# A change to a kernel

A Trainium2 kernel in raw Bass. Each change is traced through the code before it is run; then its result is given, and at the end why.

## The inputs

From the reference program:

~~~python
D_MODEL = 2048
BATCH = 1
SEQ = 256
DEPTH = 1
GRID_W = 64
CTX_LEN = 256
MIX_WIDTH = D_MODEL
DA_HEADS = 8
DA_QK_DIM = 64
DA_V_DIM = 2 * DA_QK_DIM
DA_WIDTH = DA_HEADS * DA_V_DIM
NA_HEADS = 8
NA_HEAD_DIM = 128
NA_WIDTH = NA_HEADS * NA_HEAD_DIM
NA_WIN_ROWS = 8
NA_WIN_COLS = 16
Q_BLOCK = 128
ROPE_BASE = 10000.0
NORM_EPS = 1e-6
SUBLN_EPS = 1e-5
IN_COLS = 4 * DA_WIDTH + 4 * NA_WIDTH
NA_OFF = 4 * DA_WIDTH
CHUNK = 64
D_MIX = D_MODEL
D_CONV = D_MIX // 2
D_MLSTM = D_MIX - D_CONV
CONV_K = 3
M_HEADS = 8
M_HEAD_DIM = D_MLSTM // M_HEADS
D_IN = 3 * D_CONV + 4 * D_MLSTM + 2 * M_HEADS
PEER_HEADS = 8
N_KEYS = 128
N_EXPERTS = N_KEYS * N_KEYS
PEER_TOPK = 16
PEER_QDIM = 256
PEER_HALF = PEER_QDIM // 2
PEER_BLOCK = 128
ALPHA = (2 * DEPTH) ** 0.25
BETA = (8 * DEPTH) ** -0.25
LN_EPS = 1e-5
_drawn_inputs = setup_inputs
def setup_inputs(seed=0):
    out = dict(first_inputs(seed))
    for name, value in second_inputs(seed + 1).items():
        if name != "x":
            out[name + "_2"] = value
    return out
def setup_inputs(seed=0):
    import zlib
    import numpy as np
    out = dict(_drawn_inputs(seed))
    spreads = {}
    factors = {'norm_g': 8.0,
     'b_mod': 3.572,
     'lam_q1': 8.0,
     'lam_k1': 8.0,
     'lam_q2': 3.851,
     'lam_k2': 8.0,
     'subln_g': 8.0,
     'rpb': 8.0,
     'ln_in_b_2': 4.67,
     'conv_b_2': 8.0,
     'mh_norm_g_2': 5.159,
     'ln1_b_2': 5.065,
     'ln2_b_2': 5.616}
    for name, (base, spread) in spreads.items():
        noise = np.random.default_rng([zlib.crc32(name.encode()), seed]).standard_normal(out[name].shape)
        drawn = base * np.exp(spread * noise) if base else spread * noise
        out[name] = __import__('jax').numpy.asarray(drawn.astype(out[name].dtype))
    for name, factor in factors.items():
        out[name] = (out[name] * factor).astype(out[name].dtype)
    return out
~~~

## The kernel

This version passes the check below. Parts that the changes do not touch are left out, as marked.

~~~python
import concourse.bass as bass
from concourse import mybir
from contextlib import ExitStack, contextmanager
T = 256
D = 2048
P = 128
KT = D // P
TT = T // P
WA = 1024
HEADS = 8
SLAB = 1024
LAMBDA_INIT = 0.2
MASKED = -1e30
ALPHA = 2 ** 0.25
N_KEYS = 128
# ... lines 16 to 19 left out
C_IDENT, C_ONES, C_TRI, C_IOTA = 0, 128, 256, 384
C_PERM, C_COS, C_SIN, C_NAMASK, C_EYE8 = 512, 640, 896, 1152, 1216
C_KEEP, C_ALL = 512, 1224
H_OFFSET = 212960
@contextmanager
def loop(eng, count, step=1):
    with eng.Fori(0, count // step) as i:
        yield i * step if step > 1 else i
def peer_block_kernel(nc, io):
    F, R = mybir.dt.float32, mybir.dt.float32r
# ... lines 30 to 32 left out
    X = mybir.AxisListType.X
    ds = bass.ds
# ... lines 35 to 38 left out
    def sem(name):
        used.append(nc.alloc_semaphore(name=name))
        return used[-1]
    def clear_last_stage(pool):
        for s in to_clear:
            pool.sem_clear(s)
    @contextmanager
    def stage():
        with nc.Block() as block:
            yield block
        for s in to_clear:
            nc.release_semaphore(s)
        to_clear[:] = used
        used.clear()
    with ctx:
# ... lines 54 to 61 left out
        multiplied = lasting_sem("multiplied")
# ... lines 63 to 65 left out
        def past(reg, n, scale=1):
            return n if reg is None else (reg if scale == 1 else reg * scale) + n
        def pairs(eng, before, body, items=2 * HEADS):
# ... lines 69 to 75 left out
        def wait_multiplied(eng, reg, n):
            eng.wait_ge(multiplied, halves(reg, n) + 4)
# ... lines 78 to 98 left out
        def round_slab(act, reg, m):
            raw_wait(act, (reg, m))
            for x, half in enumerate(HALVES):
                act.wait_ge(multiplied, halves(reg, m) + (x + 1))
                act.activation(w_hi[m % 2][:, half], raw[:, m % NRAW, half], ACT.Copy).then_inc(hi_ready, 1)
        def split_slab(dve, reg, m):
            for x, half in enumerate(HALVES):
                dve.wait_ge(hi_ready, halves(reg, m) + (x + 1))
                dve.tensor_tensor(w_lo[m % 2][:, half], raw[:, m % NRAW, half], w_hi[m % 2][:, half].bitcast(F),
                                  ALU.subtract).then_inc(lo_ready, 1)
# ... lines 109 to 134 left out
        PS = ctx.enter_context(nc.psum_tensor("PS", [P, 8, 512], F))
        cst = keep("cst", [P, C_KEEP])
        ident = cst[:, C_IDENT:C_IDENT + P]
        h_dram = nc.dram_tensor("h_dram", (P, TT, D), F, kind="Internal").ap()
        x_tok = io["x"].rearrange("(t p) d -> p t d", p=P)
        g_dram = nc.dram_tensor("g_dram", (N_KEYS * N_KEYS * T, 1), F, kind="Internal").ap()
        g_blank = g_dram.rearrange("(i n c) o -> i n (c o)", n=16, c=N_KEYS * T // 16)
        g_by_row = g_dram.rearrange("(i j t) o -> i j (t o)", j=N_KEYS, t=T)
        g_blanked = lasting_sem("g_blanked")
# ... lines 144 to 147 left out
        def bcast(row):
            return bass.AP(row.tensor, row.offset, [[0, P], [1, row.shape[-1]]])
# ... lines 150 to 171 left out
        base = {}
# ... lines 173 to 284 left out
        h_buf = nc.alloc_sbuf_tensor_at("h_buf", [P, TT, D], F, offset=H_OFFSET)
# ... lines 286 to 290 left out
        with ExitStack() as first:
            def buf(name, shape, dt=F, where=first):
                return where.enter_context(nc.sbuf_tensor(name, shape, dt))
# ... lines 294 to 309 left out
            def opening(q_sb, k_sb, v_sb, g_sb, at, ph):
# ... lines 311 to 360 left out
                with stage() as blk:
# ... lines 362 to 387 left out
                    def _(pool):
# ... lines 389 to 402 left out
                    def _(pe):
# ... lines 404 to 468 left out
                        for part, nt in ((0, 4), (1, 2)):
                            for c in range(2):
                                m1 = m0 + 20 + 16 * part + 8 * c
# ... lines 472 to 482 left out
                    def _(act):
# ... lines 484 to 556 left out
                        for part, dst, nt in ((0, v_sb, 4), (1, g_sb, 2)):
                            for c in range(2):
                                m1 = m0 + 20 + 16 * part + 8 * c
# ... lines 560 to 567 left out
                    def _(dve):
# ... lines 569 to 602 left out
                        def modulate(k):
# ... lines 604 to 611 left out
                            for w in range(2):
                                part = xT[:, k, w * T:(w + 1) * T]
# ... lines 614 to 645 left out
                        def rope(x):
                            is_key, n = TURNS[x]
                            src = staged_k[:, n % KB, :] if is_key else staged_q[:, n % 4, :]
                            dst = (k_sb if is_key else q_sb)[:, n, 0:T]
# ... lines 650 to 655 left out
                            dve.tensor_tensor(dst, roped[:, x % 2, 0, :], roped[:, x % 2, 1, :], ALU.add).then_inc(turned, 1)
                        dve.sem_inc(lo_ready, 2 * N_MOD)
# ... lines 658 to 677 left out
            def weigh_a(dve, step, g, mean, root):
                part = (1.0 - LAMBDA_INIT) ** 2
                if g == 0:
                    dve.tensor_scalar(ss[:, 1, :, :], ss[:, 0, :, :], 1.0 / P / part, 1e-5 / part, ALU.mult, ALU.add)\
                       .then_inc(mean, 1)
                if 1 <= g < 5:
                    g3 = o_b[:, (g - 1) // 2, (g - 1) % 2 * 512:((g - 1) % 2 + 1) * 512].rearrange("p (h c) -> p h c", c=P)
                    step(dve.tensor_tensor(g3, g3, sub_g[:, None, :].broadcast_to([P, 4, P]), ALU.mult))
                if g == 5:
                    dve.wait_ge(root, 1)
                    step(dve.reciprocal(ss[:, 2, :, :], ss[:, 0, :, :]))
                if 6 <= g < 6 + HEADS:
                    for t in range(TT):
                        at = slice((g - 6) * P, (g - 5) * P)
                        dve.scalar_tensor_tensor(o_a[:, t, at], o_a[:, t, at], ss[:, 2, g - 6, t:t + 1], o_b[:, t, at],
                                                 ALU.mult, ALU.mult)
            def mask_bias(dve, n):
                if n == 0:
# ... lines 696 to 705 stand in the diff
                        load_slabs(sp, src_b, m0, NRAW, N_WIN_B)
                        load_slabs(sp, src_out, base["out"], 0, NRAW)
# ... lines 708 to 731 stand in the diff
                                    if part == 3 and g % 2 == 0 and 0 <= gq < 4:
                                        act.wait_ge(gate_mm, gq + 1)
                                        act.activation(gate_b[:, gq * 512:(gq + 1) * 512], PS[:, 6 + gq % 2, :], ACT.Copy)\
                                           .then_inc(gate_out, 1)
                                wait_multiplied(act, None, m1 + 8)
                                for t in range(nt):
                                    i = act.activation(dst[:, t, c * 512:(c + 1) * 512], PS[:, 4 * ((c + 1) % 2) + t, :],
                                                       ACT.Copy if part == 2 else ACT.Silu)
                                i.then_inc(copied, 1)
# ... lines 741 to 935 stand in the diff
                                for i, x in enumerate(("sc_b", "at_b", "atT_b")))
                sm = buf("sm_b", [P, 2, 4], F, ph)
                names = ("head_in", "scores", "biased", "mx", "exps", "recips", "attnT", "attnT_sb", "pv", "o_out")
                head_in, scores, biased, mx, exps, recips, attnT, attnT_sb, pv, o_out = (
                    sem("b_" + x) for x in names)
                scale = float(P) ** -0.5
                with stage() as blk:
                    @blk.gpsimd
                    def _(pool):
                        clear_last_stage(pool)
                        def stage_head(reg, n):
                            pool.tensor_copy(qs[:, n % 2, :], q_sb[:, past(reg, n), :]).then_inc(head_in, 1)
                        pool.sem_inc(head_in, 1)
                        stage_head(None, 1)
                        with loop(pool, HEADS - 2, 2) as h:
                            for n in range(2, 4):
                                pool.wait_ge(scores, h * 2 + 2 * (n - 1))
                                stage_head(h, n)
                    @blk.tensor
                    def _(pe):
                        def score(reg, e):
                            w, t = e // 2 % 2, e % 2
                            first_head = reg is None and e < 2
                            if t == 0 and not first_head:
                                pe.wait_ge(head_in, past(reg, e // 2 + 1))
# ... lines 961 to 963 left out
                            pe.matmul(PS[:, t, :], q[:, w, t * P:(t + 1) * P], k_sb[:, past(reg, e // 2), :],
                                      start=True, stop=True).then_inc(scores, 1)
                        def start():
                            pe.sem_inc(o_out, 2)
                            score(None, 0)
                            score(None, 1)
                        def item(reg, e):
                            t = e % 2
                            pe.wait_ge(exps, past(reg, e + 1, 2))
                            for c in range(4):
                                last = pe.transpose(PS[:, 4 + t, c * P:(c + 1) * P], at_[:, t, c * P:(c + 1) * P], ident)
                            last.then_inc(attnT, 1)
                            if reg is not None or e + 2 < 2 * HEADS:
                                score(reg, e + 2)
                            pe.wait_ge(attnT_sb, past(reg, e + 1, 2))
                            pe.wait_ge(o_out, past(reg, e + 1, 2))
                            for c in range(4):
                                head = e // 2 * P
                                feats = slice(head, head + P) if reg is None else ds(reg * P + head, P)
                                last = pe.matmul(PS[:, 6 + t, 0:P], atT[:, t, c * P:(c + 1) * P], v_sb[:, c, feats],
                                                 start=(c == 0), stop=(c == 3))
                            last.then_inc(pv, 1)
                        pairs(pe, start, item)
                    @blk.vector
                    def _(dve):
                        def add_bias(reg, e):
                            t = e % 2
                            dve.wait_ge(scores, past(reg, e + 1, 2))
                            dve.scalar_tensor_tensor(sc[:, t, 0:T], PS[:, t, 0:T], scale, bias[:, t, past(reg, e // 2), :],
                                                     ALU.mult, ALU.add)
                            dve.tensor_scalar(sc[:, t, T:2 * T], PS[:, t, T:2 * T], scale, None, ALU.mult).then_inc(biased, 1)
                            dve.wait_ge(biased, past(reg, e + 1, 2))
                            dve.tensor_reduce(sm[:, t, 0:1], sc[:, t, :], X, ALU.max, negate=True).then_inc(mx, 1)
                        def item(reg, e):
                            t = e % 2
                            dve.wait_ge(exps, past(reg, e + 1, 2))
                            dve.wait_ge(o_out, past(reg, e + 1, 2))
                            dve.reciprocal(sm[:, t, 2:3], sm[:, t, 1:2]).then_inc(recips, 1)
                            if reg is not None or e + 2 < 2 * HEADS:
                                add_bias(reg, e + 2)
# ... lines 1004 to 1008 left out
                    def _(act):
                        act.preload_act_table(ACT.Exp)
                        def exponential(reg, e):
                            t = e % 2
                            act.wait_ge(mx, past(reg, e + 1, 2))
                            act.activation(at_[:, t, :], sc[:, t, :], ACT.Exp, bias=sm[:, t, 0:1],
                                           accum_out=sm[:, t, 1:2]).then_inc(exps, 1)
                        def head_out(reg, e):
                            t = e % 2
                            act.wait_ge(pv, past(reg, e + 1, 2))
                            act.wait_ge(recips, past(reg, e + 1, 2))
                            head = e // 2 * P
                            feats = slice(head, head + P) if reg is None else ds(reg * P + head, P)
                            act.activation(o_b[:, t, feats], PS[:, 6 + t, 0:P], ACT.Copy,
                                           scale=sm[:, t, 2:3]).then_inc(o_out, 1)
                        def item(reg, e):
                            t = e % 2
                            act.wait_ge(attnT, past(reg, e + 1, 2))
                            act.activation(atT[:, t, :], PS[:, 4 + t, :], ACT.Copy).then_inc(attnT_sb, 1)
                            if e:
                                head_out(reg, e - 1)
                            if reg is not None or e + 1 < 2 * HEADS:
                                exponential(reg, e + 1)
                        exponential(None, 0)
                        for e in range(2):
                            item(None, e)
                        with loop(act, HEADS - 2, 2) as h:
                            for e in range(2, 6):
                                item(h, e)
# ... lines 1038 to 1080 stand in the diff
                oc_lo = buf("oc_lo", [P, KT, T], R, ph)
                final_g = buf("final_g_b", [P, D], F, ph)
                xb = buf("xb", [P, TT, D], F, ph)
                tmp = buf("tmp1", [P, TT, 512], F, ph)
                junk = buf("junk1", [P, 512], F, ph)
                msq = buf("msq", [P, TT, 5], F, ph)
                tr, rnd, cp, ob_gated, xin, gated, resid, squared, asked, given, weighted, scaled, first_tile, padded = (
                    sem(x + "_1") for x in ("tr", "rnd", "cp", "ob_gated", "xin", "gated", "resid",
                                            "squared", "asked", "given", "weighted", "scaled", "first_tile", "padded"))
                m0 = base["out"]
                with stage() as blk:
                    @blk.sync
                    def _(sp):
                        load_slabs(sp, src_out, base["out"], NRAW, N_OUT)
                        load_slabs(sp, src_in2, base["in2"], 0, NRAW)
                    @blk.gpsimd
                    def _(pool):
                        clear_last_stage(pool)
                        pool.dma_start(xb[:, :, :], x_tok).then_inc(xin, 16)
                        pool.dma_start(final_g[:, :], bcast(io["final_g"])).then_inc(xin, 16)
                        pool.dma_start(lnc[:, :, :].rearrange("p a b -> p (a b)"), io["ln_cols"]).then_inc(xin, 16)
                        pool.wait_ge(g_blanked, 256)
                        pool.memset(msq[:, :, 4:5], 1e-6 * D).then_inc(padded, 1)
                    @blk.tensor
                    def _(pe):
                        both = [o_a, o_b]
                        def turn(b):
# ... lines 1108 to 1130 left out
                    def _(act):
                        def turned(b):
                            act.wait_ge(tr, b + 1)
                            act.activation(oc_hi[:, 2 * b:2 * b + 2, :], PS[:, b % 4, :].rearrange("p (k t) -> p k t", k=2),
                                           ACT.Copy).then_inc(rnd, 1)
                        for b in range(4):
                            turned(b)
                        def square(c, t, before):
                            act.wait_ge(resid, before + t + 1)
                            act.wait_ge(squared, before + t)
                            act.activation(junk[:, :], xb[:, t, c * 512:(c + 1) * 512], ACT.Square,
                                           accum_out=msq[:, t, c:c + 1]).then_inc(squared, 1)
                        def root(t):
# ... lines 1144 to 1164 left out
                    def _(dve):
                        step = chain(dve, "dve_out1")
                        def turned(b):
                            dve.wait_ge(rnd, b + 1)
                            s = slice(2 * b, 2 * b + 2)
                            dve.tensor_tensor(oc_lo[:, s, :], PS[:, b % 4, :].rearrange("p (k t) -> p k t", k=2),
                                              oc_hi[:, s, :].bitcast(F), ALU.subtract).then_inc(cp, 1)
# ... lines 1172 to 1185 left out
                        def weigh(c, tiles):
                            cs = slice(c * 512, (c + 1) * 512)
                            for t in tiles:
                                i = dve.tensor_tensor(h_buf[:, t, cs], xb[:, t, cs], final_g[:, cs], ALU.mult)
                            step(i)
# ... lines 1191 to 1266 left out
        ss = buf2("ss2", [P, 2, 3, P])
# ... lines 1268 to 1279 left out
        (z_tr, from_act, from_dve, head_hi, parted, par_in, wg_round, wg_split, gates_done, zeroed, acc_free, vo_free) = (
            sem(x + "_2") for x in ("z_tr", "from_act", "from_dve", "head_hi", "parted", "par_in", "wg_round", "wg_split",
                                    "gates_done", "zeroed", "acc_free", "vo_free"))
        (g_abs, g_exp, g_ln, g_dve, g_tr, g_rows, g_b, g_em, g_trb, g_col, o_gate, neg_made) = (
            sem(x + "_3") for x in ("g_abs", "g_exp", "g_ln", "g_dve", "g_tr", "g_rows", "g_b", "g_em", "g_trb", "g_col",
                                    "o_gate", "neg_made"))
# ... lines 1286 to 1291 left out
        m0 = base["in2"]
        mc = m0 + 64
        mo = base["out2"]
        scale = float(P) ** -0.5
        FINISH = list(range(9, 16)) + list(range(20, 29))
        OUT2 = [(c, g) for c in range(3) for g in range(4)] + [(c, g) for c in range(3) for g in range(4, 8)] + [(3, g) for g in range(8)]
        with stage() as blk:
            @blk.sync
            def _(sp):
                load_slabs(sp, src_in2, base["in2"], NRAW, N_WIN2)
                load_slabs(sp, src_out2, base["out2"], 0, NRAW)
                load_slabs(sp, src_out2, base["out2"], NRAW, N_OUT2)
                load_slabs(sp, src_wq, base["wq"], 0, NRAW)
            @blk.gpsimd
            def _(pool):
# ... lines 1307 to 1327 left out
            def _(pe):
# ... lines 1329 to 1373 left out
                def score(e):
# ... lines 1375 to 1494 left out
                def exponentials(e):
                    w = e % 2
                    act.wait_ge(tri, e + 1)
                    a0, a1 = colb[:, 0, 0, e:e + 1], colb[:, 1, 0, e:e + 1]
                    act.activation(ee[:, w, 0, :], ee[:, w, 0, :], ACT.Exp, bias=a0)
                    act.activation(ee[:, w, 1, :], PS[:, 2 + w, P:T], ACT.Exp, bias=a0)
                    act.activation(ee[:, w, 2, :], ee[:, w, 2, :], ACT.Exp, bias=a1).then_inc(exps, 1)
# ... lines 1502 to 1628 left out
                def weigh(e):
                    w = e % 2
                    dve.wait_ge(exps, e + 1)
                    if e >= 2:
                        dve.wait_ge(nums, e - 1)
                    dve.scalar_tensor_tensor(ss[:, w, :, :].rearrange("p b t -> p (b t)"), PS[:, w, 0:3 * P], scale,
                                             ee[:, w, :, :].rearrange("p b t -> p (b t)"), ALU.mult, ALU.mult).then_inc(wts, 1)
# ... lines 1636 to 1735 left out
        GB = 2
# ... lines 1737 to 1834 left out
                    def weigh(reg, n):
                        b = n // 2 % GB
                        pool.wait_ge(gelued, max(JW, n + 2) if reg is None else reg + (n + 2))
                        wait_multiplied(pool, None if reg is None else reg * 2, v0 + 2 * n - 16)
                        pool.wait_ge(g_in[b], past(reg, 16 * (n // (2 * GB) + 1), 8 // GB))
                        two = wt[:, n:n + 2, :] if reg is None else wt[:, ds(reg + n, 2), :]
                        pool.tensor_tensor(two, two, pick[:, b, :].rearrange("p (j t) -> p j t", j=2), ALU.mult)\
                            .then_inc(weighed, 2)
# ... lines 1843 to 1875 left out
                    def score(reg, n):
                        pe.wait_ge(q_free, n + 3 if reg is None else reg + (n + 3))
                        pe.wait_ge(s_free, n + 1 if reg is None else reg + (n + 1))
                        for t in range(TT):
                            last = pe.matmul(PS[:, 4 + n % 2, t * N_KEYS:(t + 1) * N_KEYS], qp[:, n % 2, t * P:(t + 1) * P],
                                             keys[:, n if reg is None else reg + n, :], start=True, stop=True)
                        last.then_inc(s_done, 1)
# ... lines 1883 to 2084 left out
                    def square(t, half):
                        return eq[:, t, half, :].rearrange("p (k a) -> p k a", k=TOPK)
# ... lines 2087 to 2283 left out
    rpb_e = np.stack([pad[:, :, 63 - j:127 - j] for j in range(64)], axis=1).reshape(HEADS, 64, 15 * 64)
    half = lambda o: np.concatenate([feature_slabs(w_in[:, o:o + 2 * WA]), token_slabs(w_in[:, o + 2 * WA:o + 4 * WA])])
# ... lines 2286 to 2320 left out
    arrays, io = {}, {}
# ... lines 2322 to 2324 left out
        io[name] = nc.dram_tensor(f"in_{name}", a.shape, mybir.dt.from_np(a.dtype), kind="ExternalInput").ap()
# ... lines 2326 to 2329 left out
~~~

## The check

Each version is built for the chip and then run in the instruction-level simulator with its race detector on. The run must end, and the outputs must be finite and agree with the reference within bounds. A version can fail by a data race, a semaphore race, a deadlock, NaN or inf, wrong values, a read of memory that it has not written, or a refusal by the build. The simulator fills memory that was never written with NaN and refuses most reads of bytes that still belong to an earlier tile.

## Change 1, to the kernel above

~~~diff
--- before.py
+++ after.py
@@ -696,10 +696,23 @@
                     dve.wait_ge(bias_in, 64)
                 b = bias[:, n // HEADS, n % HEADS, :].rearrange("p (r c) -> p r c", c=64)
                 dve.tensor_tensor(b, b, na_mask[:, None, :].broadcast_to([P, 4, 64]), ALU.add)
-            def project(q_sb, k_sb, v_sb, g_sb, more_loads):
+            def project(q_a, k_a, v_a, q_sb, k_sb, v_sb, g_sb, ph):
                 m0 = base["b"]
+                at_ = buf("at_a", [P, 2, 512], F, ph)
+                atT = buf("atT_a", [P, 2, 512], F, ph)
+                junk = buf("junk_a", [P, P], F, ph)
+                sm = buf("sm_a", [P, 2, 12], F, ph)
+                rc = buf("rc_a", [P, 4, 2], F, ph)
+                pr = h_buf[:, 1, :].rearrange("p (t i c) -> p t i c", t=2, i=2)
                 acc_free, copied, mean, root, gate_mm, gate_out = (
                     sem(x) for x in ("acc_free_b", "copied_b", "mean_b", "root_b", "gate_mm", "gate_out"))
+                (scores, mx, nm, exps, recips, recl, attn, attnT, attnT_sb, pv, o_out, o_squared, sub_g_in) = (
+                    sem("a_" + x) for x in ("scores", "mx", "nm", "exps", "recips", "recl", "attn", "attnT", "attnT_sb",
+                                            "pv", "o_out", "o_squared", "sub_g_in"))
+                ITEMS = 2 * HEADS
+                SCORE_BANK, TURN_BANK, OUT_BANK = (4, 6), 2, 3
+                def feats(e):
+                    return slice(e // 2 * P, (e // 2 + 1) * P)
                 with stage() as blk:
                     @blk.sync
                     def _(sp):
@@ -708,24 +721,64 @@
                     @blk.gpsimd
                     def _(pool):
                         clear_last_stage(pool)
-                        more_loads(pool)
+                        pool.dma_start(sub_g[:, :], bcast(io["subln_g"])).then_inc(sub_g_in, 16)
+                        pool.wait_ge(pv, ITEMS)
+                        for t in range(TT):
+                            for r2 in range(2):
+                                r = 2 * t + r2
+                                pool.dma_start(bias[64 * r2:64 * r2 + 64, t, :, :],
+                                               io["rpb_e"][:, :, (7 - r) * 64:(11 - r) * 64].rearrange("h j c -> j h c"))\
+                                    .then_inc(bias_in, 16)
+                        pool.wait_ge(bias_in, 64)
+                        pool.memset(h_buf[:, 1, :], 0.0).then_inc(blank, 1)
+                        pool.wait_ge(blank, 1)
+                        for c in range(16):
+                            pool.dma_start(g_blank[:, c, :], h_buf[:, 1, :]).then_inc(g_blanked, 16)
                     @blk.scalar
                     def _(act):
                         act.sem_inc(acc_free, 2)
-                        for part, dst, width in ((0, q_sb, T), (1, k_sb, 2 * T)):
-                            m1 = m0 + 16 * part
-                            with loop(act, HEADS, 2) as j:
-                                for u in range(2):
-                                    round_slab(act, j * 2, m1 + 2 * u + 1)
-                                    round_slab(act, j * 2, m1 + 2 * u + 2)
-                                    wait_multiplied(act, j * 2, m1 + 2 * u + 2)
-                                    act.activation(dst[:, j + u, :], PS[:, u, 0:width], ACT.Copy).then_inc(acc_free, 1)
+                        act.preload_act_table(ACT.Exp)
+                        def exponentials(e):
+                            t = e % 2
+                            act.wait_ge(nm, e + 1)
+                            if e >= 2:
+                                act.wait_ge(attn, e - 1)
+                            for i in range(2):
+                                act.activation(pr[:, t, i, :], PS[:, SCORE_BANK[t] + i, :], ACT.Exp, bias=sm[:, t, 2 + i:3 + i],
+                                               scale=0.125, accum_out=sm[:, t, 4 + i:5 + i]).then_inc(exps, 1)
+                        def turned(e):
+                            act.wait_ge(attnT, e + 1)
+                            if e >= 2:
+                                act.wait_ge(pv, e - 1)
+                            act.activation(atT[:, e % 2, :], PS[:, TURN_BANK, :], ACT.Copy).then_inc(attnT_sb, 1)
+                        def square(e):
+                            act.wait_ge(o_out, e + 1)
+                            if e:
+                                act.wait_ge(o_squared, e)
+                            act.activation(junk[:, :], o_a[:, e % 2, feats(e)], ACT.Square,
+                                           accum_out=ss[:, 0, e // 2, e % 2:e % 2 + 1]).then_inc(o_squared, 1)
+                        exponentials(0)
+                        for i in range(ITEMS):
+                            dst, width = (q_sb, T) if i < HEADS else (k_sb, 2 * T)
+                            round_slab(act, None, m0 + 2 * i + 1)
+                            if i:
+                                turned(i - 1)
+                            if i + 1 < ITEMS:
+                                exponentials(i + 1)
+                            round_slab(act, None, m0 + 2 * i + 2)
+                            if i:
+                                square(i - 1)
+                            wait_multiplied(act, None, m0 + 2 * i + 2)
+                            act.activation(dst[:, i % HEADS, :], PS[:, i % 2, 0:width], ACT.Copy).then_inc(acc_free, 1)
+                        turned(ITEMS - 1)
                         for part, dst, nt in ((2, v_sb, 4), (3, g_sb, 2)):
                             for c in range(2):
                                 m1 = m0 + 16 * part + 8 * c
                                 for g in range(8):
                                     round_slab(act, None, m1 + g + 1)
-                                    if (part, c, g) == (2, 0, 2):
+                                    if (part, c, g) == (2, 0, 1):
+                                        square(ITEMS - 1)
+                                    if (part, c, g) == (2, 0, 4):
                                         act.wait_ge(mean, 1)
                                         act.activation(ss[:, 0, :, :], ss[:, 1, :, :], ACT.Sqrt).then_inc(root, 1)
                                     gq = (8 * c + g) // 2 - 1
@@ -741,195 +794,107 @@
                     @blk.vector
                     def _(dve):
                         step = chain(dve, "dve_b")
-                        for part in range(2):
-                            with loop(dve, HEADS, 2) as j:
-                                for s in range(4):
-                                    split_slab(dve, j * 2, m0 + 16 * part + s + 1)
+                        def maxima(e):
+                            t = e % 2
+                            dve.wait_ge(scores, e + 1)
+                            dve.tensor_reduce(sm[:, t, 0:2], PS[:, SCORE_BANK[t]:SCORE_BANK[t] + 2, :], X, ALU.max).then_inc(mx, 1)
+                            dve.wait_ge(mx, e + 1)
+                            dve.tensor_scalar(sm[:, t, 2:4], sm[:, t, 0:2], -0.125, None, ALU.mult).then_inc(nm, 1)
+                        def weigh(e):
+                            t = e % 2
+                            dve.wait_ge(exps, 2 * e + 2)
+                            dve.reciprocal(rc[:, e % 4, :], sm[:, t, 4:6]).then_inc(recips, 1)
+                            dve.wait_ge(recips, e + 1)
+                            dve.scalar_tensor_tensor(sm[:, t, 8:9], rc[:, e % 4, 1:2], lam[:, 7:8], sm[:, t, 4:5],
+                                                     ALU.mult, ALU.mult).then_inc(recl, 1)
+                            dve.wait_ge(recl, e + 1)
+                            if e >= 2:
+                                dve.wait_ge(attnT, e - 1)
+                            dve.scalar_tensor_tensor(at_[:, t, :], pr[:, t, 1, :], sm[:, t, 8:9], pr[:, t, 0, :],
+                                                     ALU.mult, ALU.add).then_inc(attn, 1)
+                        def head_out(e):
+                            dve.wait_ge(pv, e + 1)
+                            dve.tensor_scalar(o_a[:, e % 2, feats(e)], PS[:, OUT_BANK, 0:P], rc[:, e % 4, 0:1], None, ALU.mult)\
+                               .then_inc(o_out, 1)
+                        maxima(0)
+                        weigh(0)
+                        for i in range(ITEMS):
+                            split_slab(dve, None, m0 + 2 * i + 1)
+                            if i + 1 < ITEMS:
+                                maxima(i + 1)
+                            split_slab(dve, None, m0 + 2 * i + 2)
+                            if i:
+                                head_out(i - 1)
+                            if i + 1 < ITEMS:
+                                weigh(i + 1)
                         for g in range(32):
                             split_slab(dve, None, m0 + 32 + g + 1)
-                            if g < 2 * HEADS:
-                                mask_bias(dve, g)
-                            weigh_a(dve, step, g, mean, root)
+                            if g == 0:
+                                head_out(ITEMS - 1)
+                            if g == 2:
+                                dve.wait_ge(o_squared, ITEMS)
+                                dve.wait_ge(sub_g_in, 16)
+                            if g >= 2:
+                                weigh_a(dve, step, g - 2, mean, root)
+                            if 8 <= g < 8 + 2 * HEADS:
+                                mask_bias(dve, g - 8)
                     @blk.tensor
                     def _(pe):
-                        for part, cols in ((0, slice(0, T)), (1, slice(0, 2 * T))):
-                            m1 = m0 + 16 * part
-                            with loop(pe, HEADS, 2) as j:
-                                for u in range(2):
-                                    pe.wait_ge(acc_free, j + (8 * part + u + 1))
-                                    for half in range(2):
-                                        feature_slab(pe, PS[:, u, cols], j * 2, m1 + 2 * u + half, half, x_hi, x_lo, cols)
+                        def score(e):
+                            t = e % 2
+                            if e >= 2:
+                                pe.wait_ge(exps, 2 * (e - 2) + 2)
+                            for i in range(2):
+                                r = slice(64 * i, 64 * i + 64)
+                                last = pe.matmul(PS[:, SCORE_BANK[t] + i, :], q_a[r, e // 2, t * P:(t + 1) * P], k_a[r, e // 2, :],
+                                                 start=True, stop=True)
+                            last.then_inc(scores, 1)
+                        def turn(e):
+                            pe.wait_ge(attn, e + 1)
+                            if e:
+                                pe.wait_ge(attnT_sb, e)
+                            for c in range(4):
+                                last = pe.transpose(PS[:, TURN_BANK, c * P:(c + 1) * P], at_[:, e % 2, c * P:(c + 1) * P], ident)
+                            last.then_inc(attnT, 1)
+                        def product(e):
+                            pe.wait_ge(attnT_sb, e + 1)
+                            if e:
+                                pe.wait_ge(o_out, e)
+                            for c in range(4):
+                                last = pe.matmul(PS[:, OUT_BANK, 0:P], atT[:, e % 2, c * P:(c + 1) * P], v_a[:, c, feats(e)],
+                                                 start=(c == 0), stop=(c == 3))
+                            last.then_inc(pv, 1)
+                        score(0)
+                        score(1)
+                        for i in range(ITEMS):
+                            cols = slice(0, T) if i < HEADS else slice(0, 2 * T)
+                            pe.wait_ge(acc_free, i + 1)
+                            feature_slab(pe, PS[:, i % 2, cols], None, m0 + 2 * i, 0, x_hi, x_lo, cols)
+                            if i:
+                                product(i - 1)
+                            feature_slab(pe, PS[:, i % 2, cols], None, m0 + 2 * i + 1, 1, x_hi, x_lo, cols)
+                            turn(i)
+                            if i + 2 < ITEMS:
+                                score(i + 2)
                         for part, nt in ((2, 4), (3, 2)):
                             for c in range(2):
                                 m1 = m0 + 16 * part + 8 * c
                                 if part == 2 and c == 1:
                                     pe.wait_ge(acc_free, 18)
+                                    pe.wait_ge(o_out, ITEMS)
                                 if part == 3:
                                     pe.wait_ge(copied, c + 1)
                                 b0 = 4 * ((c + 1) % 2)
                                 for g in range(8):
                                     token_slab(pe, [PS[:, b0 + t, :] for t in range(nt)], None, m1 + g, g, x_hi, x_lo)
+                                    if (part, c, g) == (2, 0, 0):
+                                        product(ITEMS - 1)
                                     if (part, c) == (3, 0) and g % 2:
                                         gq = g // 2
                                         if gq >= 2:
                                             pe.wait_ge(gate_out, gq - 1)
                                         pe.matmul(PS[:, 6 + gq % 2, :], cst[:, C_ONES:C_ONES + P],
                                                   gate_sum[:, gq * 512:(gq + 1) * 512], start=True, stop=True).then_inc(gate_mm, 1)
-            def attend_a(q_sb, k_sb, v_sb, g_sb, ph):
-                qs = buf("qs_a", [P, 2, T], F, ph)
-                ks = buf("ks_a", [P, 2, 2 * T], F, ph)
-                pr = [buf(f"pr_a{i}", [P, 2, 512], F, ph) for i in range(2)]
-                at_ = buf("at_a", [P, 2, 512], F, ph)
-                atT = buf("atT_a", [P, 2, 512], F, ph)
-                sm = buf("sm_a", [P, 2, 12], F, ph)
-                junk = buf("junk_a", [P, P], F, ph)
-                rc = buf("rc_a", [P, 4, 2], F, ph)
-                names = ("head_in", "scores", "mx", "nm", "exps", "recips", "recl", "attn", "attnT", "attnT_sb",
-                         "pv", "o_out", "o_squared", "sub_g_in")
-                (head_in, scores, mx, nm, exps, recips, recl, attn, attnT, attnT_sb, pv, o_out, o_squared, sub_g_in) = (
-                    sem("a_" + x) for x in names)
-                with stage() as blk:
-                    @blk.gpsimd
-                    def _(pool):
-                        clear_last_stage(pool)
-                        pool.dma_start(sub_g[:, :], bcast(io["subln_g"])).then_inc(sub_g_in, 16)
-                        def stage_head(reg, n):
-                            pool.tensor_copy(qs[:, n % 2, :], q_sb[:, past(reg, n), :])
-                            pool.tensor_copy(ks[:, n % 2, :], k_sb[:, past(reg, n), :]).then_inc(head_in, 1)
-                        pool.sem_inc(head_in, 1)
-                        stage_head(None, 1)
-                        with loop(pool, HEADS - 2, 2) as h:
-                            for n in range(2, 4):
-                                pool.wait_ge(scores, h * 2 + 2 * (n - 1))
-                                stage_head(h, n)
-                        pool.wait_ge(sub_g_in, 16)
-                    @blk.tensor
-                    def _(pe):
-                        def score(reg, e):
-                            w, t = e // 2 % 2, e % 2
-                            first_head = reg is None and e < 2
-                            if t == 0 and not first_head:
-                                pe.wait_ge(head_in, past(reg, e // 2 + 1))
-                            if e >= 2:
-                                pe.wait_ge(exps, past(reg, 2 * (e - 2) + 2, 4))
-                            q, k = (q_sb, k_sb) if first_head else (qs, ks)
-                            for i in range(2):
-                                r = slice(64 * i, 64 * i + 64)
-                                last = pe.matmul(PS[:, 2 * t + i, :], q[r, w, t * P:(t + 1) * P], k[r, w, :],
-                                                 start=True, stop=True)
-                            last.then_inc(scores, 1)
-                        def turn(reg, e):
-                            t = e % 2
-                            pe.wait_ge(attn, past(reg, e + 1, 2))
-                            for c in range(4):
-                                last = pe.transpose(PS[:, 4 + t, c * P:(c + 1) * P], at_[:, t, c * P:(c + 1) * P], ident)
-                            last.then_inc(attnT, 1)
-                        def product(reg, e):
-                            t = e % 2
-                            pe.wait_ge(attnT_sb, past(reg, e + 1, 2))
-                            pe.wait_ge(o_out, past(reg, e + 1, 2))
-                            for c in range(4):
-                                head = e // 2 * P
-                                feats = slice(head, head + P) if reg is None else ds(reg * P + head, P)
-                                last = pe.matmul(PS[:, 6 + t, 0:P], atT[:, t, c * P:(c + 1) * P], v_sb[:, c, feats],
-                                                 start=(c == 0), stop=(c == 3))
-                            last.then_inc(pv, 1)
-                        def item(reg, e):
-                            if reg is not None or e + 2 < 2 * HEADS:
-                                score(reg, e + 2)
-                            if e:
-                                product(reg, e - 1)
-                            turn(reg, e)
-                        pe.sem_inc(o_out, 2)
-                        score(None, 0)
-                        score(None, 1)
-                        for e in range(2):
-                            item(None, e)
-                        with loop(pe, HEADS - 2, 2) as h:
-                            for e in range(2, 6):
-                                item(h, e)
-                        for e in range(2 * HEADS - 2, 2 * HEADS):
-                            item(None, e)
-                        product(None, 2 * HEADS - 1)
-                    @blk.vector
-                    def _(dve):
-                        def maxima(reg, e):
-                            t = e % 2
-                            dve.wait_ge(scores, past(reg, e + 1, 2))
-                            dve.tensor_reduce(sm[:, t, 0:2], PS[:, 2 * t:2 * t + 2, :], X, ALU.max).then_inc(mx, 1)
-                            dve.wait_ge(mx, past(reg, e + 1, 2))
-                            dve.tensor_scalar(sm[:, t, 2:4], sm[:, t, 0:2], -0.125, None, ALU.mult).then_inc(nm, 1)
-                        def weigh(reg, e):
-                            t = e % 2
-                            dve.wait_ge(exps, past(reg, 2 * e + 2, 4))
-                            dve.reciprocal(rc[:, e % 4, :], sm[:, t, 4:6]).then_inc(recips, 1)
-                            dve.wait_ge(recips, past(reg, e + 1, 2))
-                            dve.scalar_tensor_tensor(sm[:, t, 8:9], rc[:, e % 4, 1:2], lam[:, 7:8], sm[:, t, 4:5],
-                                                     ALU.mult, ALU.mult).then_inc(recl, 1)
-                            dve.wait_ge(recl, past(reg, e + 1, 2))
-                            dve.scalar_tensor_tensor(at_[:, t, :], pr[t][:, 1, :], sm[:, t, 8:9], pr[t][:, 0, :],
-                                                     ALU.mult, ALU.add).then_inc(attn, 1)
-                        def head_out(reg, e):
-                            t = e % 2
-                            dve.wait_ge(pv, past(reg, e + 1, 2))
-                            head = e // 2 * P
-                            feats = slice(head, head + P) if reg is None else ds(reg * P + head, P)
-                            dve.tensor_scalar(o_a[:, t, feats], PS[:, 6 + t, 0:P], rc[:, e % 4, 0:1], None, ALU.mult).then_inc(o_out, 1)
-                        def item(reg, e):
-                            if reg is not None or e + 2 < 2 * HEADS:
-                                maxima(reg, e + 2)
-                            if e:
-                                head_out(reg, e - 1)
-                            if reg is not None or e + 1 < 2 * HEADS:
-                                weigh(reg, e + 1)
-                        maxima(None, 0)
-                        maxima(None, 1)
-                        weigh(None, 0)
-                        for e in range(2):
-                            item(None, e)
-                        with loop(dve, HEADS - 2, 2) as h:
-                            for e in range(2, 6):
-                                item(h, e)
-                        for e in range(2 * HEADS - 2, 2 * HEADS):
-                            item(None, e)
-                        head_out(None, 2 * HEADS - 1)
-                    @blk.scalar
-                    def _(act):
-                        act.preload_act_table(ACT.Exp)
-                        def exponentials(reg, e):
-                            t = e % 2
-                            act.wait_ge(nm, past(reg, e + 1, 2))
-                            for i in range(2):
-                                act.activation(pr[t][:, i, :], PS[:, 2 * t + i, :], ACT.Exp, bias=sm[:, t, 2 + i:3 + i],
-                                               scale=0.125, accum_out=sm[:, t, 4 + i:5 + i]).then_inc(exps, 1)
-                        def square(reg, e):
-                            t = e % 2
-                            act.wait_ge(o_out, past(reg, e + 3, 2))
-                            head = e // 2 * P
-                            feats = slice(head, head + P) if reg is None else ds(reg * P + head, P)
-                            act.wait_ge(o_squared, past(reg, e + 1, 2))
-                            act.activation(junk[:, :], o_a[:, t, feats], ACT.Square,
-                                           accum_out=ss[:, 0, past(reg, e // 2), t:t + 1]).then_inc(o_squared, 1)
-                        def item(reg, e):
-                            t = e % 2
-                            if e >= 2:
-                                square(reg, e - 2)
-                            act.wait_ge(attnT, past(reg, e + 1, 2))
-                            act.activation(atT[:, t, :], PS[:, 4 + t, :], ACT.Copy).then_inc(attnT_sb, 1)
-                            if reg is not None or e + 2 < 2 * HEADS:
-                                exponentials(reg, e + 2)
-                        exponentials(None, 0)
-                        exponentials(None, 1)
-                        act.sem_inc(o_squared, 1)
-                        for e in range(2):
-                            item(None, e)
-                        with loop(act, HEADS - 2, 2) as h:
-                            for e in range(2, 6):
-                                item(h, e)
-                        for e in range(2 * HEADS - 2, 2 * HEADS):
-                            item(None, e)
-                        square(None, 2 * HEADS - 2)
-                        square(None, 2 * HEADS - 1)
             def attend_b(q_sb, k_sb, v_sb, g_sb, bias, ph):
                 qs = nc.alloc_sbuf_tensor_at("qs_b", [P, 2, T], F, offset=x_at)
                 sc, at_, atT = (nc.alloc_sbuf_tensor_at(x, [P, 2, 512], F, offset=x_at + (2 * i + 1) * 2048)
@@ -1038,43 +1003,25 @@
                         for e in range(2 * HEADS - 2, 2 * HEADS):
                             item(None, e)
                         head_out(None, 2 * HEADS - 1)
-            for n in ("a", "b"):
-                with ExitStack() as ph:
-                    q_at = nc.sbuf_base
-                    q_sb = buf(f"q_{n}", [P, HEADS, T], F, ph)
-                    k_sb = buf(f"k_{n}", [P, HEADS, 2 * T], F, ph)
-                    v_sb = buf(f"v_{n}", [P, 4, WA], F, ph)
-                    g_sb = o_b if n == "a" else buf("g_b", [P, TT, WA], F, ph)
-                    bias = None
-                    if n == "b":
-                        bias = buf("bias", [P, TT, HEADS, T], F, ph)
-                        bias_in, blank = sem("bias_in"), sem("blank")
-                    def more_loads(pool):
-                        for t in range(TT):
-                            for r2 in range(2):
-                                r = 2 * t + r2
-                                pool.dma_start(bias[64 * r2:64 * r2 + 64, t, :, :],
-                                               io["rpb_e"][:, :, (7 - r) * 64:(11 - r) * 64].rearrange("h j c -> j h c"))\
-                                    .then_inc(bias_in, 16)
-                        pool.wait_ge(bias_in, 64)
-                        wait_multiplied(pool, None, base["b"] + 34)
-                        pool.memset(h_buf[:, 1, :], 0.0).then_inc(blank, 1)
-                        pool.wait_ge(blank, 1)
-                        for c in range(16):
-                            pool.dma_start(g_blank[:, c, :], h_buf[:, 1, :]).then_inc(g_blanked, 16)
-                    g_late = g_sb
-                    if n == "b":
-                        gate_b = buf("gate_b", [P, D], F, ph)
-                    with ExitStack() as ph2:
-                        if n == "a":
-                            opening(q_sb, k_sb, v_sb, g_sb, q_at, ph2)
-                        else:
-                            project(q_sb, k_sb, v_sb, g_sb, more_loads)
-                    with ExitStack() as ph2:
-                        if n == "a":
-                            attend_a(q_sb, k_sb, v_sb, g_sb, ph2)
-                        else:
-                            attend_b(q_sb, k_sb, v_sb, g_sb, bias, ph2)
+            with ExitStack() as ph:
+                q_at = nc.sbuf_base
+                q_a = buf("q_a", [P, HEADS, T], F, ph)
+                k_a = buf("k_a", [P, HEADS, 2 * T], F, ph)
+                v_a = buf("v_a", [P, 4, WA], F, ph)
+                with ExitStack() as ph2:
+                    opening(q_a, k_a, v_a, o_b, q_at, ph2)
+                q_b = buf("q_b", [P, HEADS, T], F, ph)
+                k_b = buf("k_b", [P, HEADS, 2 * T], F, ph)
+                v_b = nc.alloc_sbuf_tensor_at("v_b", [P, 4, WA], F, offset=q_at)
+                bias = nc.alloc_sbuf_tensor_at("bias", [P, TT, HEADS, T], F, offset=q_at + 4 * WA * 4)
+                gate_b = nc.alloc_sbuf_tensor_at("gate_b", [P, D], F, offset=q_at + (4 * WA + TT * HEADS * T) * 4)
+                bias_in, blank = sem("bias_in"), sem("blank")
+                g_late = nc.alloc_sbuf_tensor_at("g_b", [P, TT, WA], F, offset=nc.sbuf_base)
+                with ExitStack() as ph2:
+                    project(q_a, k_a, v_a, q_b, k_b, v_b, g_late, ph2)
+                with ExitStack() as ph2:
+                    buf("rest_b", [P, TT * WA], F, ph2)
+                    attend_b(q_b, k_b, v_b, g_late, bias, ph2)
             late.close()
             with ExitStack() as ph:
                 oc_hi = buf("oc_hi", [P, KT, T], R, ph)
~~~

### Trace

1. Hunks in order.
 - `project` takes `q_a, k_a, v_a` too. It allocates `at_a`, `atT_a`, `junk_a`, `sm_a`, `rc_a`, views `h_buf[:, 1, :]` as `pr`, and makes thirteen `a_` semaphores. Banks are 4-5/6-7 (scores), 2 (transposes), 3 (outputs).
 - Pool: loads `sub_g`, waits `pv`, loads `bias`, clears `h_buf[:, 1, :]`, blanks `g_dram`.
 - Act, DVE, PE: the q/k loops are unrolled to 16 items, each with one attention item woven in. `weigh_a` shifts by 2, `mask_bias` by 8, `square(15)` and `head_out(15)` fall in the v part.
 - `attend_a` goes.
 - Allocation: `v_b`, `bias`, `gate_b` overlay `q_a/k_a/v_a`. `g_b` is placed at `nc.sbuf_base`; `rest_b` reserves it later.

2. Overlay arithmetic, per partition. `q_a` is 8192 B at q_at+0, `k_a` 16384 at +8192, `v_a` 16384 at +24576, end +40960. `q_b` ends at +49152 and `k_b` at +65536. `v_b` is 0..16384, `bias` 16384..32768, `gate_b` 32768..40960. They tile the old region exactly. `g_b` is 65536..73728, which is exactly `at_a` (4096) plus `atT_a` (4096). `junk_a`, `sm_a`, `rc_a` follow: 512+96+32, top +74368.

3. Does that fit? The former second phase reached +73728, and `attend_b` still sits above that same mark. Project's peak grows by 640 B. The base is in left-out lines, so the total cannot be formed; the opening's extra buffers above +40960 are also unseen. `pr` in `h_buf` is 2*2*512*4 = 8192 B, one row, ending at 212960+16384 = 229344, under 229376.

4. Slab numbering. The old call used `m1 + 2 * u + half` with `j * 2` added, giving base+2i and base+2i+1; for i=8 that is base+16, matching the old part 1. Rounding runs one slab ahead, `m0 + 2 * i + 1` and `+ 2`, as before. Item 15 ends with slab m0+31 multiplied and m0+32 rounded; the v loop starts at `m1 + g + 1` = m0+33. Continuous.

5. First trips, is there a cycle? PE issues `score(0)`, `score(1)`. DVE `maxima(0)` gives nm=1, Act gives exps=2, DVE `weigh(0)` gives attn=1. PE item 0 needs `acc_free` 1 (preset 2), multiplies m0, m0+1, then `turn(0)` with attn 1, then `score(2)` with exps 2. Act at i=0 rounds m0+1, runs `exponentials(1)` (nm 2 from DVE after its first split), rounds m0+2. DVE `weigh(1)` waits exps 4, already issued by Act before its final copy wait. No circular wait.

6. Middle trip, i=7. Act rounds m0+15 (needs m0+13 multiplied, item 6), `turned(6)` needs attnT 7 (end of PE item 6) and pv 5. `exponentials(8)` needs nm 9, from `score(8)` at the end of PE item 6, and attn 7. Act rounds m0+16 after PE's first slab of item 7. PE `product(6)` needs attnT_sb 7, given before that round, and o_out 6. DVE splits m0+16, then `head_out(6)` on pv 7. Act `square(6)` waits o_out 7 after its round, so DVE's split is not held. DVE `weigh(8)` needs exps 18 and attnT 7. PE `turn(7)` needs attn 8, produced in DVE's trip 6. Each wait points backwards.

7. Last trips. i=15: `turn(15)` needs attn 16 from DVE trip 14. Act does its copy, then `turned(15)`, then rounds m0+33. PE runs slab m0+32, then `product(15)` with attnT_sb 16 and o_out 15. DVE splits m0+33, `head_out(15)` on pv 16. Act rounds m0+34, then `square(15)` on o_out 16. DVE g=2 needs m0+35 rounded, which follows `square(15)`, then `o_squared` 16. Mean is made at g=2; Act waits for it at (2,0,4); `root` is read at DVE g=7. It drains.

8. PSUM reuse. Do v accumulators in banks 4-7 meet a live score? PE reached them through `turn(15)`, whose attn 16 followed exps 32, which followed mx. Banks 0-3 at c=1: `acc_free` 18 is 2+16, `o_out` 16 frees bank 3, and `product(15)` waited attnT_sb 16, freeing bank 2. Part 3 uses 4, 5 after `copied` 1 and gate sums use 6, 7. In the loop, `turn(e)` waits attnT_sb e, `product(e)` waits o_out e, `score(e)` waits exps 2e-2. The two half-head scores use different row tiles but different banks. The Trainium skill (PSUM page) forbids only the same bank for different row tiles, so they are legal.

9. Small-buffer reuse, slot t=e%2. Act `exponentials(e)` overwrites `sm[...,4:6]` and `pr`; readers are `weigh(e-2)`, closed by `wait_ge(attn, e - 1)`. `sm[...,2:4]` is overwritten by `maxima(e)` after `scores` e+1, itself after exps of e-2. `at_` is overwritten after attnT e-1, `atT` after pv e-1. `rc[e%4]` is read by `head_out(e)`, at most two items later. Same-engine reads of fresh values wait on mx, recips, recl. `junk` waits `o_squared` e. Clean.

10. Overlay lifetimes. `v_b` is written by Act after part 2's multiplies, whereas `q_a/k_a` are last read by `score(15)` at i=13. The Trainium skill's TensorE page says MATMULs start and complete in program order, so `multiplied` covers it. `bias` loads wait `pv` 16, covering both `k_a` and `v_a`. `gate_b` is written after `gate_mm`, a later matmul than `product(15)`. `g_b` is written in part 3, after PE's last read of `at_` and `atT`; DVE's last write to `at_` came before that read.

11. `h_buf[:, 1, :]`: the memset lost its wait on base+34. Pool's `pv` 16 follows attnT 16, attn 16 and the last `pr` read, so ordering holds. Could `gate_sum` or the mask live in that row? The old memset after slab 34 preceded their last uses, so neither can.

12. The removed `attend_a` waits: staging copies and `head_in` vanish because heads are indexed directly; `sub_g_in` is now awaited by DVE before `weigh_a(1)`. `bias_in` totals 64 and `g_blanked` 256. `mask_bias` runs g=8..23, n=0..15, all sixteen. `weigh_a` reaches g=13 at trip 15.

13. Are `g_b` or `gate_b` read after their stack closes? The consumers are left out. The later stage takes 63528 B from the base after `late.close()`. `gate_b` moved down from +65536 to +32768, and the former lowest survivor stood at +40960. It would be hit only if `late` held under about 30 KiB; `x_hi` and `x_lo` alone are 32 KiB each if they live there, though that line is unseen.

14. Weighing: no printed line yields a race, cycle or stale read. The riskiest access is Act's write of `g_b` over `at_a/atT_a`, closed by `product(15)` standing before the part 3 multiplies that Act waits on. Remaining doubt is space and the left-out readers of `gate_b`. The forecast is a pass.

Verdict before the run: it passes the check (chance of passing: 80 in 100).

### Result

The version passed the check. It also gave the right result on a Trainium2 chip.

## Why change 1 passed

A near version failed with a data race:

~~~text
PsumBankConflict: PSUM bank conflict (core 0): Activation READ(PS) and the earlier PE WRITE(PS) both use PSUM bank 0, partitions 0-31, and nothing orders them: the earlier instruction is PE instruction #1748 and engine Activation is only synchronized with PE instructions through #1724.
Prior Instruction I-4830 :  PE Matmult out=[dt.float32@PS_set:[[4096, 128], [1, 256]]] in=[dt.float32r@x_hi_set+7680:[[8192, 128], [1, 256]], dt.float32r@w_lo1_set+896:[[1024, 128], [1, 128]]] start_tensor_calc=False stop_tensor_calc=True tile_size=(128, 128) tile_position=(0, 0)  update:S[multiplied]++1
[cut]
~~~

From that version to this one:

~~~diff
--- before.py
+++ after.py
@@ -769,5 +769,5 @@
                             if i:
                                 square(i - 1)
-                            wait_multiplied(act, None, m0 + 2 * i + 1)
+                            wait_multiplied(act, None, m0 + 2 * i + 2)
                             act.activation(dst[:, i % HEADS, :], PS[:, i % 2, 0:width], ACT.Copy).then_inc(acc_free, 1)
                         turned(ITEMS - 1)
~~~

The tight place is the accumulator copy in `project`. Item `i` multiplies two slabs into bank `i % 2`: `feature_slab(..., m0 + 2 * i, 0, ...)` and then `feature_slab(..., m0 + 2 * i + 1, 1, ...)`. Act must copy the bank only after the second. `wait_multiplied(act, None, m0 + 2 * i + 2)` names the slab after both, so slab `m0 + 2 * i + 1` is covered.

The near version waited for `m0 + 2 * i + 1`, one slab short, which covers only the first. Its message fits: the unordered PE write is in bank 0, 256 columns wide, reads `x_hi_set+7680` (tile 15 of 512) with `stop_tensor_calc=True`, and increments `multiplied`. That is the last matmul of a query item. Act was synchronized only through #1724, not #1748. The message as shown prints no Act instruction, but the reader is the `PS[:, i % 2, 0:width]` copy: it is Act's only read of bank 0 in the item loop, and the one line that differs is its wait.

The old loop had the same protection, `wait_multiplied(act, j * 2, m1 + 2 * u + 2)`. The rule comes from the code's slab count. The message shows the race, and the PSUM page says that two engines on one bank and quadrant at once collide. The full version passed the simulator and gave the right result on a chip. The near version on a chip: not run.

The trace in hindsight. The forecast was right, but no step tested the copy's own wait. Step 4 counted the slabs and step 5 only named "its final copy wait", so the line that the near version breaks was never closed. Steps 5 to 10 decided the pass by tracing the attention waits and overlays. Step 11 inferred from the old order that the mask and `gate_sum` do not live in that row, and steps 3 and 13 rested on left-out allocations. The build and pass settle the space doubt, and the correct outputs settle the `gate_b` readers for this layout.

To carry over. When a loop over two-slab accumulations is unrolled and other work is woven in, check that the wait before each bank's copy counts past the second slab, not just the first.
